# A change to a kernel

A Trainium2 kernel in Tile. Each change is traced through the code before it is run; then its result is given, and at the end why.

## The inputs

From the reference program:

~~~python
D_MODEL = 1024
BATCH = 1
SEQ = 256
DEPTH = 1
GRID_W = 64
CTX_LEN = 256
N_HEADS_M = 4
HEAD_DIM_M = 128
W_M = N_HEADS_M * HEAD_DIM_M
N_HEADS_H = 4
HEAD_DIM_H = 128
W_H = N_HEADS_H * HEAD_DIM_H
CONV_K = 3
CHUNK_M = 64
CHUNK_H = 32
N_EXPERTS = 32
TOP_K = 4
D_EXPERT = D_MODEL
SWIGLU_LIMIT = 7.0
SWIGLU_ALPHA = 1.702
MOE_BLOCK = 256
EPS = 1e-6
SPLIT_SIZES = (2 * W_M, W_M, W_M, W_H, W_H, W_H, 2 * W_H, D_MODEL, D_MODEL, 4 * N_HEADS_M)
SPLIT_POINTS = tuple(np.cumsum(SPLIT_SIZES)[:-1].tolist())
N_IN = int(sum(SPLIT_SIZES))
kernel_name = 'hybrid_mlstm_hgrn2_moe_dit'
_drawn_inputs = setup_inputs
def setup_inputs(seed: int = 0) -> dict:
    key = jax.random.key(seed)
    ks = jax.random.split(key, 32)
    nrm = jax.random.normal
    D, F, E, H = D_MODEL, D_EXPERT, N_EXPERTS, N_HEADS_M
    i_bias = 0.1 * nrm(ks[10], (DEPTH, 2, H))
    f_bias = 3.0 + 3.0 * jax.random.uniform(ks[11], (DEPTH, 2, H))
    b_in = jnp.concatenate([0.02 * nrm(ks[12], (DEPTH, N_IN - 4 * H)),
                            jnp.concatenate([i_bias, f_bias], axis=1).reshape(DEPTH, 4 * H)], axis=-1)
    return {
        'x': nrm(ks[0], (BATCH, SEQ, D)),
        'c': nrm(ks[1], (BATCH, D)),
        'ctx': nrm(ks[2], (BATCH, CTX_LEN, D)),
        'c_ctx': nrm(ks[3], (D,)),
        'w_ada': 0.5 * D ** -0.5 * nrm(ks[4], (DEPTH, D, 6 * D)),
        'b_ada': 0.02 * nrm(ks[5], (DEPTH, 6 * D)),
        'norm_mix_pre': 1.0 + 0.05 * nrm(ks[6], (DEPTH, D)),
        'norm_mix_post': 1.0 + 0.05 * nrm(ks[7], (DEPTH, D)),
        'norm_ffn_pre': 1.0 + 0.05 * nrm(ks[8], (DEPTH, D)),
        'norm_ffn_post': 1.0 + 0.05 * nrm(ks[9], (DEPTH, D)),
        'w_in': D ** -0.5 * nrm(ks[13], (DEPTH, D, N_IN)),
        'b_in': b_in,
        'conv_w': (CONV_K * CONV_K) ** -0.5 * nrm(ks[14], (DEPTH, CONV_K, CONV_K, 2 * W_M)),
        'lb_raw': 0.1 * nrm(ks[15], (DEPTH + 1, 2, W_H)),
        'm_norm': 1.0 + 0.05 * nrm(ks[16], (DEPTH, W_M)),
        'h_norm': 1.0 + 0.05 * nrm(ks[17], (DEPTH, W_H)),
        'w_pa': W_M ** -0.5 * nrm(ks[18], (DEPTH, W_M, D)),
        'w_pb': W_H ** -0.5 * nrm(ks[19], (DEPTH, W_H, D)),
        'w_out': D ** -0.5 * nrm(ks[20], (DEPTH, D, D)),
        'w_router': D ** -0.5 * nrm(ks[21], (DEPTH, D, E)),
        'b_router': 0.01 * nrm(ks[22], (DEPTH, E)),
        'w_gu': D ** -0.5 * nrm(ks[23], (DEPTH, E, D, 2 * F)),
        'b_gu': 0.02 * nrm(ks[24], (DEPTH, E, 2 * F)),
        'w_dn': F ** -0.5 * nrm(ks[25], (DEPTH, E, F, D)),
        'b_dn': 0.02 * nrm(ks[26], (DEPTH, E, D)),
    }
def setup_inputs(seed=0):
    import zlib
    import numpy as np
    out = dict(_drawn_inputs(seed))
    spreads = {}
    factors = {'norm_ffn_post': 3.786, 'lb_raw': 8.0, 'b_router': 4.083, 'b_gu': 8.0, 'b_dn': 8.0}
    for name, (base, spread) in spreads.items():
        noise = np.random.default_rng([zlib.crc32(name.encode()), seed]).standard_normal(out[name].shape)
        drawn = base * np.exp(spread * noise) if base else spread * noise
        out[name] = __import__('jax').numpy.asarray(drawn.astype(out[name].dtype))
    for name, factor in factors.items():
        out[name] = (out[name] * factor).astype(out[name].dtype)
    return out
~~~

## The kernel

This version passes the check below. Parts that the changes do not touch are left out, as marked.

~~~python
from contextlib import ExitStack
import concourse.bass as bass
import concourse.tile as tile
from concourse import mybir
from concourse._compat import with_exitstack
F32 = mybir.dt.float32
F32R = mybir.dt.float32r
BF = mybir.dt.bfloat16
I32 = mybir.dt.int32
U32 = mybir.dt.uint32
AF = mybir.ActivationFunctionType
OP = mybir.AluOpType
AX = mybir.AxisListType
PSUM = bass.MemoryType.PSUM
P = 128
D = 1024
KB = 8
T = 256
NTOK = 512
HM = 4
E = 32
CAP = 64
# ... lines 23 to 44 left out
        same = s // (2 * b) == t // (2 * b)
# ... lines 46 to 54 left out
def layer_kernel(ctx: ExitStack, tc, x, ctxt, w_ada, b_ada, n_mix_post, n_ffn_post, w_in, b_in, w_pa, w_pb, w_out,
                 w_router, b_router, w_gu, b_gu, w_dn, b_dn, consts, vecs, out, dbg=None):
# ... lines 57 to 60 left out
    w_gu, b_gu, w_dn, b_dn = w_gu[0], b_gu[0], w_dn[0], b_dn[0]
    def show(name, ap):
        if dbg is not None and name in dbg:
            nc.gpsimd.dma_start(dbg[name], ap)
    def pool(name, space=None, stack=ctx):
        kw = {} if space is None else {"space": space}
        return stack.enter_context(tc.tile_pool(name=name, bufs=1, reuse_waits="tile", **kw))
# ... lines 68 to 71 left out
    ident = cp.tile([P, P], F32, name="ident")
# ... lines 73 to 75 left out
    iot = cp.tile([P, CAP], F32, name="iot")
# ... lines 77 to 82 left out
    bgu = cp.tile([P, 512], F32, name="bgu")
# ... lines 84 to 94 left out
    hmh = keep.tile([P, 4 * 512], F32, name="hmh")
# ... lines 96 to 98 left out
    px = pool("px", PSUM)
# ... lines 100 to 169 left out
    banks = []
# ... lines 171 to 218 left out
        nc.scalar.activation(dst, src, AF.Ln, bias=eps, scale=1.0 / n)
# ... lines 220 to 231 left out
    def after(instructions):
        stack = ExitStack()
        for i_ in () if in_order else instructions:
            stack.enter_context(tc.issue_after(i_.ins))
        return stack
# ... lines 237 to 249 left out
    def tokens_T(toks, chunks=(0, 1)):
        for i in chunks:
            for g in range(2):
# ... lines 253 to 255 left out
                dst = xs[:, 4 * g:4 * g + 4, i * P:(i + 1) * P]
# ... lines 257 to 260 left out
    def modulate(r, ks=range(KB)):
# ... lines 262 to 293 left out
    def ada_b(i, between=lambda: None):
# ... lines 295 to 299 left out
        col = lambda c0: cols[:, c0 + 2 * i:c0 + 2 * i + 2][:, None, :].to_broadcast([P, 2, 2])
# ... lines 301 to 306 left out
    def first_mm(u, i):
# ... lines 308 to 440 left out
    def hgrn_head(h):
        q = hqT[:, h]
        rl = (h, 4 + h)
# ... lines 444 to 446 left out
        G = hq_.tile([P, 2, T], F32, name="G", tag="G_", bufs=1)
# ... lines 448 to 458 left out
        ks = hq_.tile([P, T], F32, name="ks", tag="ks", bufs=1)
        nc.gpsimd.tensor_tensor(ks, kk[rl[0]][:, 0:T], kk[rl[1]][:, 0:T], op=OP.add)
        yield
        for d in range(2):
# ... lines 463 to 472 left out
            first, last = (0, 1) if d == 0 else (1, 0)
# ... lines 474 to 508 left out
        for ch in range(2):
# ... lines 510 to 521 left out
        for ch in range(2):
# ... lines 523 to 539 left out
        for ch in range(2):
# ... lines 541 to 601 left out
        for dst, base, col in ((gi, 0, 0), (gf, 64, 1)):
# ... lines 603 to 657 left out
    def mlstm_head(h):
# ... lines 659 to 661 left out
        for ch in range(2):
            nc.tensor.matmul(sA[:, ch], kT[:, h, T + ch * P:T + (ch + 1) * P], qT[:, h], start=True, stop=True)
        for ch in range(2):
# ... lines 665 to 672 left out
        W = []
# ... lines 674 to 691 left out
        for tch in range(2):
# ... lines 693 to 709 left out
            dst = h_m[:, tch, h * P:(h + 1) * P]
            nc.vector.tensor_scalar(dst, o[:, 0, 0:P], dn2[:, 0:1], None, op0=OP.mult)
            nc.vector.scalar_tensor_tensor(dst, o[:, 1, 0:P], dn2[:, 1:2], dst, op0=OP.mult, op1=OP.add)
# ... lines 713 to 715 left out
    def late_pool():
# ... lines 717 to 722 left out
        L["mo"], L["hg"] = L["moh"][:, 0], L["moh"][:, 1]
        L["ga"], L["gb"] = (xr[:, i * 2 * D:(i + 1) * 2 * D].rearrange("p (k t) -> p k t", t=T) for i in range(2))
        L["g1n"] = lp.tile([P, D], F32, name="g1n")
# ... lines 726 to 730 left out
        for hf in range(2):
# ... lines 732 to 738 left out
    def router_columns():
        t = psm.tile([P, 4, P], F32, name="s2t", tag="tr", bufs=1)
        ji = lambda a: a.rearrange("p (j i) -> p j i", j=2)
        for hf, rows_, dst in ((0, slice(64, 128, 32), s2c), (1, slice(0, 64, 32), a2c)):
            for i in range(4):
                nc.tensor.transpose(t[:, i], ada_sb[:, hf, i * P:(i + 1) * P], ident)
            nc.vector.tensor_copy(ji(dst), t[:, :, rows_].rearrange("p i j -> p j i"))
        nc.vector.scalar_tensor_tensor(a2c, a2c, 1.0, cols[:, N_FFN:N_FFN + KB], op0=OP.add, op1=OP.mult)
        b = psm.tile([P, E], F32, name="sbp", tag="tr", bufs=1)
        for k in range(KB):
            nc.tensor.matmul(b, s2c[:, k:k + 1].to_broadcast([P, P]), wr_sb[:, k], start=(k == 0), stop=(k == KB - 1))
        nc.vector.tensor_add(br_sb, br_sb, b)
        nc.vector.tensor_tensor(wr_sb, wr_sb, a2c[:, :, None].to_broadcast([P, KB, E]), op=OP.mult)
    def ada_rows():
        router_columns()
        dr = tc.dram_tile([8, 512], F32, name="dr")
        for hf in range(2):
            nc.sync.dma_start(dr[4 * hf:4 * hf + 4, :], ada_sb[0:P:32, hf])
        for i, dst, vec in ((0, L["g1n"], n_mix_post[0]), (3, g2n, n_ffn_post[0])):
            nc.sync.dma_start(dst, bass.AP(tensor=dr.tensor, offset=dr.offset + 1024 * i, ap=[[0, P], [1, D]]))
            nrm = M["mp"].tile([P, D], F32, name="nrm", tag="wt1")
            nc.sync.dma_start(nrm, bcast_rows(vec, D))
            nc.vector.tensor_mul(dst, dst, nrm)
    def ev_gate(n, c0, blk):
        def ev(b):
            nc.scalar.activation(L[n][:, blk], b[:, 0:T], AF.Identity, bias=bi(c0 + blk * P))
        return ev
    units = []
    def unit(load, run, before=None, after_=None):
# ... lines 768 to 803 left out
    def head_norms():
        step(100)
        gmo, ghg, gga = (L[n] for n in ("mo", "hg", "ga"))
# ... lines 807 to 815 left out
        with after(exps[-8:] + [ex]):
# ... lines 817 to 823 left out
        for i, (src, gate, nrm) in enumerate(((h_m, gmo, MN), (h_h, ghg, HN))):
            for h in range(HM):
                tr = psm.tile([P, 2, P], F32, name="tra", tag="A", bufs=2)
                for ch in range(2):
                    sl = src[:, ch, h * P:(h + 1) * P]
                    nc.vector.tensor_scalar(sl, sl, hss[:, 8 * i + 4 * ch + h:8 * i + 4 * ch + h + 1], None, op0=OP.mult)
                    nc.tensor.transpose(tr[:, ch], sl, ident)
# ... lines 831 to 833 left out
                nc.scalar.copy(hi[:, h], gate[:, h])
                nc.vector.tensor_sub(lo[:, h], gate[:, h], hi[:, h].bitcast(F32))
    sg3 = []
    first = True
    for c0, n, cnt_ in ((HG, "hg", 2), (MO, "mo", 2), (GA, "ga", 4), (GB, "gb", 4)):
        for cc in range(cnt_):
            unit(win(c0 + 256 * cc), blocks_T(T, ev_gate(n, c0, 2 * cc), ev_gate(n, c0, 2 * cc + 1)),
                 to_late if first else head_norms if (n, cc) == ("gb", 2) else None)
            first = False
# ... lines 843 to 846 left out
    def small_loads():
# ... lines 848 to 853 left out
        for dst, c0 in ((tri, C_TRI), (idb, C_ID), (iot, C_IOT), (ecol, C_ROW)):
            nc.gpsimd.tensor_copy(dst, tmp[:, c0:c0 + dst.shape[-1]])
        nc.sync.dma_start(wr_sb, w_router.rearrange("(k p) e -> p k e", p=P))
        nc.sync.dma_start(br_sb, bcast_rows(b_router, E))
        nc.sync.dma_start(bgu, b_gu.rearrange("e (j f) -> (e j) f", f=512))
    first_ev = [ev_hq(j) for j in range(4)] + [ev_conv(0, False), ev_conv(1, False)]
    with tc.manual_schedule():
        in_order.append(True)
        nxt = split(units[1][0](), nc.gpsimd)
# ... lines 863 to 879 left out
    hq_ = hg2.enter_context(tc.tile_pool(name="hq_", bufs=1, side="right", reuse_waits="tile"))
# ... lines 881 to 889 left out
    pts = px.tile([P, 4, P], F32, name="pts", tag="xp")
    nc.vector.memset(pts, 0.0)
    moe = ExitStack()
    wr1 = wr2 = None
    NR = 9
    order = [0, 1, 2, 8, 6, 5, 4, 7, 3]
# ... lines 896 to 902 stand in the diff
        i = order[(n_chunk[0] - 1) % len(order)]
        return (wr1 if i < 3 else wr2 if i < 8 else fxh).tile([P, 4096], dtype, name="wc", tag=f"c{i}")
    def rows_of(w, e, r0, n):
        a = w[e, r0:r0 + n * P, :] if type(e) is int else w[bass.ds(e, 1), r0:r0 + n * P, :].rearrange("o r f -> (o r) f")
        return a.rearrange("(k p) f -> p k f", p=P)
    def load_gu(e, i, fill=True):
        t = chunk().rearrange("p (k f) -> p k f", k=2)
        part = lambda j, n=1: nc.sync.dma_start(t[:, j:j + n], rows_of(w_gu, e, (2 * i + j) * P, n))
# ... lines 911 to 919 left out
    gu_first = []
    mraw = [None, None]
    def first_gu(i, j):
        if len(gu_first) <= i:
            first_loads[i] = load_gu(turn[0], i, False)
            gu_first.append(first_loads[i][0])
# ... lines 926 to 939 left out
    for i, u in enumerate(units[1:], 1):
# ... lines 941 to 943 left out
        cur, nxt = nxt, prep(units[i + 1] if i + 1 < len(units) else (lambda: mraw[0],))
        for j, blk in enumerate(u[1](*cur)):
            blk()
            for _ in range(rest_at.get((i, j), 0)):
                next(rest)
            if len(convs) > 2 or i > 0 and convs:
                with after(mods[-1:]):
                    convs.pop(0)()
            step(2 if work and len(work) <= 2 or i > 11 else 1)
            for f, *args in load_at.get((i, j), ()):
                if not gu_first:
# ... lines 955 to 959 left out
                    rl = pool("rl", stack=moe)
                    hb0, hb2 = (rl.tile([P, 2, D], BF, name=n) for n in ("hb0", "hb2"))
# ... lines 962 to 964 left out
        if i == 1:
            with after(sig[-1:] + tps[-1:]):
# ... lines 967 to 971 left out
    mcur = nxt
    gga, ggb = L["ga"], L["gb"]
    aT = [(L["aT"][:, 0, i], L["aT"][:, 1, i]) for i in range(2)]
    hand = tc.manual_schedule()
    hand.__enter__()
    yh, yl = (xl.rearrange("p k t -> p (k t)")[:, i * 2 * D:(i + 1) * 2 * D].rearrange("p (k t) -> p k t", t=T)
              for i in range(2))
    wo = [None] * 4
    def split_out(q_, hl_, eng, w):
        nc.scalar.copy(hl_[0], w)
        eng.tensor_tensor(hl_[1], w, hl_[0].bitcast(F32), op=OP.subtract)
        wo[q_] = [a.rearrange("p (k f) -> p k f", k=KB) for a in hl_]
    def low_part(blk):
        nc.vector.tensor_sub(yl[:, blk], gga[:, blk], yh[:, blk].bitcast(F32))
    t, load_part = load_gu(turn[1], 0, False)
    gu_second = [t]
    def parts_of(blks):
        for blk in blks:
            nc.scalar.copy(yh[:, blk], gga[:, blk])
        for blk in blks:
            low_part(blk)
    def load_out(q_, t):
        nc.sync.dma_start(t.rearrange("p (k f) -> p k f", k=KB),
                          w_out[:, 256 * q_:256 * q_ + 256].rearrange("(k p) f -> p k f", p=P))
    for n_ in range(4):
        q_, i = divmod(n_, 2)
        if n_ < 3:
            mnxt = prep(((lambda: mraw[1], merges[2], lambda: hmh)[n_],))
# ... lines 1000 to 1005 left out
        elif n_ == 1:
            merges[3](hmh)
        elif n_ == 2:
# ... lines 1009 to 1013 left out
            load_out(3, hmh)
# ... lines 1015 to 1017 left out
        blks = [slice(4 * q_ + 2 * j2, 4 * q_ + 2 * j2 + 2) for j2 in range(2)]
        for j2, blk in enumerate(blks):
            b = mm_bank()
            for j in range(2):
                cs_ = slice((2 * j2 + j) * P, (2 * j2 + j + 1) * P)
# ... lines 1023 to 1033 left out
    split_out(3, split_tiles(), nc.gpsimd, hmh)
    halves_ = [slice(512 * hf, 512 * hf + 512) for hf in range(2)]
# ... lines 1036 to 1038 left out
    hb1 = ada_sb.rearrange("p a b -> p (a b)").bitcast(BF).rearrange("p (c d) -> p c d", c=2)
    lsum = ada_sb[:, 1, 256:320].rearrange("p (c e) -> p c e", c=2)
    toks_ = [slice(ch * P, (ch + 1) * P) for ch in range(2)]
    banks_ = {}
    def terms(ch, q_, part, ks):
        b = banks_.setdefault((ch, q_ // 2), None)
        if b is None:
            b = banks_[ch, q_ // 2] = mm_bank()
        l, r = ((0, 0), (1, 0), (0, 1))[part]
        for k in ks:
            nc.tensor.matmul(b[:, (q_ % 2) * 256:(q_ % 2) * 256 + 256], (yh, yl)[l][:, k, toks_[ch]], wo[q_][r][:, k],
                             start=(part == 0 and k == 0), stop=(part == 2 and k == KB - 1), skip_group_check=True)
    def leave(ch, hf, between=lambda: None):
        b = banks_[ch, hf]
        nc.scalar.activation(h2[:, ch, halves_[hf]], b, AF.Square, accum_out=ys2[:, ch, hf:hf + 1])
        end = between()
        nc.vector.tensor_mul(ybuf[:, ch, halves_[hf]], b, L["g1n"][:, halves_[hf]])
        return end
    def first_norm(ch):
        r1 = yss[:, ch:ch + 1]
        nc.vector.tensor_add(r1, ys2[:, ch, 0:1], ys2[:, ch, 1:2])
        return rstd_begin(r1, r1, D)
    def residual(ch, hf):
        hs_, r1 = halves_[hf], yss[:, ch:ch + 1]
        nc.vector.scalar_tensor_tensor(x1[:, ch, hs_], ybuf[:, ch, hs_], r1, x1[:, ch, hs_], op0=OP.mult, op1=OP.add)
    def second_norm(ch):
        r2 = yss[:, 2 + ch:3 + ch]
        nc.vector.tensor_add(r2, xs2[:, ch, 0:1], xs2[:, ch, 1:2])
        return rstd_begin(r2, r2, D)
# ... lines 1068 to 1071 left out
        for ch in range(2):
            terms(ch, 0, part, six)
    for ch in range(2):
# ... lines 1075 to 1077 left out
        for ch in range(2):
# ... lines 1079 to 1081 left out
    for q_ in (2, 3):
        for part in range(3):
            terms(0, q_, part, range(KB))
    end1 = leave(0, 1, lambda: first_norm(0))
    for q_ in (2, 3):
        for part in range(3):
            terms(1, q_, part, range(KB))
    end1()
    for hf in range(2):
# ... lines 1091 to 1093 left out
    xT = [[hmh[:, g * 512:(g + 1) * 512].rearrange("p (k t) -> p k t", t=P) for g in range(2)] for ch in range(2)]
    trT = ada_sb[:, 1, 0:2 * P]
    lsum = ada_sb[:, 1, 256:320].rearrange("p (c e) -> p c e", c=2)
    lg = rl.tile([P, 2, E], F32, name="lg")
    top = rl.tile([P, 2, 8], F32, name="top")
    idx = rl.tile([P, 2, 8], U32, name="idx")
    idf = rl.tile([P, 2, 8], F32, name="idf")
    mbf = rl.tile([P, 2, E], BF, name="mbf")
    R = rl.tile([P, 2, E], F32, name="R")
    cnt = rl.tile([P, E], I32, name="cnt")
    cmax = rl.tile([P, 1], I32, name="cmax")
    eq = hmh[:, 1792:2048].rearrange("p (c j e) -> p c j e", c=2, j=4)
    oh0 = hmh[:, 1024:1088].bitcast(BF).rearrange("p (c s) -> p c s", c=2)
    hb = [hb0, hb1, hb2]
    big = hmh[:, 1152:1216].rearrange("p (c e) -> p c e", c=2)
    lgs = [None, None]
    def turned(ch, g):
        tr = psm.tile([P, 4, P], F32, name="trr", tag="A", bufs=2)
        for k in range(4):
            nc.tensor.transpose(tr[:, k], x1[:, ch, (4 * g + k) * P:(4 * g + k + 1) * P], ident)
        return tr
    def logits(ch):
        lT = psm.tile([P, P], F32, name="lT", tag="O", bufs=1)
        for g in range(2):
            for k in range(4):
                nc.tensor.matmul(lT[32 * k:32 * k + 32], wr_sb[:, 4 * g + k], xT[ch][g][:, k], start=(g == 0),
                                 stop=(g == 1), skip_group_check=True)
        return lT
    def logits_back(ch, lT):
        l_sb = trT[:, ch * P:(ch + 1) * P]
        nc.scalar.copy(l_sb, lT)
        lgs[ch] = psm.tile([P, 4, E], F32, name="lgs", tag="tr", bufs=1)
        nc.tensor.transpose(lgs[ch].rearrange("p k e -> p (k e)"), l_sb, ident)
    def select(ch):
        nc.vector.tensor_reduce(lsum[:, ch], lgs[ch].rearrange("p k e -> p e k"), AX.X, OP.add)
        nc.vector.scalar_tensor_tensor(lg[:, ch], lsum[:, ch], yss[:, 2 + ch:3 + ch], br_sb, op0=OP.mult, op1=OP.add)
        nc.vector.max(top[:, ch], lg[:, ch])
        nc.vector.max_index(idx[:, ch], top[:, ch], lg[:, ch])
        nc.vector.tensor_copy(idf[:, ch], idx[:, ch])
        nc.vector.tensor_tensor(eq[:, ch], ecol[:, None, :].to_broadcast([P, 4, E]),
# ... lines 1134 to 1150 stand in the diff
        nc.vector.tensor_add(R[:, ch], rk[:, ch], big[:, ch])
        nc.vector.tensor_scalar(oh0[:, ch], iot, R[:, ch, turn[0]:turn[0] + 1], None, op0=OP.is_equal)
    def part(i, ch, hf, eng=nc.scalar):
        d, h, x_, r2 = hb[i][:, ch, halves_[hf]], h2[:, ch, halves_[hf]], x1[:, ch, halves_[hf]], yss[:, 2 + ch:3 + ch]
        if i == 2:
            eng.tensor_tensor(d, h, hb1[:, ch, halves_[hf]], op=OP.subtract)
        elif i == 1:
            nc.scalar.copy(d, h)
        else:
            nc.scalar.activation(d, x_, AF.Identity, scale=r2)
    def rest(ch, hf, eng):
        h, x_, r2, h0 = h2[:, ch, halves_[hf]], x1[:, ch, halves_[hf]], yss[:, 2 + ch:3 + ch], hb0[:, ch, halves_[hf]]
        if eng is nc.vector:
# ... lines 1164 to 1167 left out
    def first_tokens(ch):
        for i in range(3):
            for k in range(KB):
                nc.tensor.matmul(xp[:, k], hb[i][:, ch, k * P:(k + 1) * P], oh0[:, ch],
                                 start=(ch == 0 and i == 0 and k == 0), stop=(ch == 1 and i == 2), skip_group_check=True)
    def modulated(xg, xp):
        for k in range(KB):
            nc.scalar.activation(xg[:, k], xp[:, k], AF.Identity, scale=a2c[:, k:k + 1], bias=s2c[:, k:k + 1])
# ... lines 1176 to 1179 left out
    pb = pool("pb", PSUM, moe)
    nc.scalar.copy(xT[0][0], t00)
    nc.scalar.copy(xT[0][1], t01)
# ... lines 1183 to 1195 left out
    nc.scalar.copy(xT[1][1], t11)
    part(0, 0, 1)
    rest(0, 1, nc.gpsimd)
    lT = logits(1)
    logits_back(1, lT)
    select(0)
    end2()
# ... lines 1203 to 1209 stand in the diff
    part(0, 1, 1)
    part(1, 0, 1)
    part(2, 0, 0, nc.gpsimd)
    part(2, 0, 1, nc.gpsimd)
    token_slots(0)
    nc.tensor.matmul(rk[:, 1], onb, mbf[:, 0], start=True, stop=False)
    nc.tensor.matmul(rk[:, 1], tri, mbf[:, 1], start=False, stop=True)
# ... lines 1217 to 1225 left out
    xg = hmh[:, 0:512].rearrange("p (k c) -> p k c", k=KB)
    modulated(xg, xp)
    for ch in range(2):
        nc.tensor.matmul(rk[:, 2], onb, mbf[:, ch], start=(ch == 0), stop=(ch == 1))
    nc.vector.tensor_copy(big[:, 0], rk[:, 2])
    L["stack"].close()
    front.close()
    wr2 = rpool("wr2", moe)
    for i in range(3, 8):
        wr2.tile([P, 4096], F32, name="wc", tag=f"c{i}")
    rt = mo = rpool("rt", moe)
    scr = rt.tile([P, 2048], F32, name="scr")
    tw = rt.tile([P, 2, 4], F32, name="tw")
    tsm = rt.tile([P, 2], F32, name="tsm")
    shape = [P, 2, 4, E]
    wsel = rl.tile([P, 2, E], F32, name="wsel")
    wT = scr[:, 1536:1792]
    bdn = scr[:, 1792:2048]
    cmf, nk, emf, mk, mk64 = (hmh[:, c:c + E] for c in (1728, 1760, 1216, 1248, 1280))
    t8, i8, mf, im = hmh[:, 1312:1320], hmh[:, 1320:1328].bitcast(U32), hmh[:, 1328:1330], hmh[:, 1332:1336]
# ... lines 1246 to 1254 stand in the diff
    nc.vector.max_index(i8, t8, cmf)
    nc.vector.tensor_copy(mf[:, 0:1], i8[:, 0:1])
    nc.vector.tensor_scalar(mk, ecol, mf[:, 0:1], None, op0=OP.is_equal)
    nc.vector.tensor_scalar(nk, mk, -1.0, 1.0, op0=OP.mult, op1=OP.add)
    nc.vector.tensor_mul(emf, ecol, nk)
    nc.vector.scalar_tensor_tensor(emf, mk, float(EH), emf, op0=OP.mult, op1=OP.add)
    nc.vector.tensor_copy(emf[:, EH:EH + 1], mf[:, 0:1])
    nc.vector.tensor_copy(emi, emf)
    def exchanged(dst, src):
        nc.vector.tensor_tensor(t2, src, mk[:, None, :].to_broadcast([P, 2, E]), op=OP.mult)
        nc.vector.tensor_reduce(mf, t2, AX.X, OP.add)
        nc.vector.tensor_tensor(t2, src, nk[:, None, :].to_broadcast([P, 2, E]), op=OP.mult)
        for ch in range(2):
            nc.vector.scalar_tensor_tensor(dst[:, ch, 0:E], mk, src[:, ch, EH:EH + 1], t2[:, ch], op0=OP.mult, op1=OP.add)
        nc.vector.tensor_copy(dst[:, :, EH], mf)
        nc.vector.tensor_scalar(dst[:, :, E], mf, -float(CAP) if dst is Rv else 0.0, None, op0=OP.add)
    exchanged(Rv, R)
    nc.vector.tensor_scalar(mk64, mk, float(CAP), float(CAP), op0=OP.mult, op1=OP.add)
# ... lines 1273 to 1276 left out
    for ch in range(2):
        nc.vector.tensor_tensor(R[:, ch], R[:, ch], mk64, op=OP.subtract)
    id4, pk4 = (a.rearrange("p (e j) -> p e j", j=4) for a in (ident, pk))
    t4 = hmh[:, 1536:1536 + P].rearrange("p (e j) -> p e j", j=4)
    m4 = mk[:, :, None].to_broadcast([P, E, 4])
    nc.vector.tensor_tensor(t4, id4, m4, op=OP.mult)
# ... lines 1283 to 1289 stand in the diff
        nc.scalar.activation(tw[:, ch], top[:, ch, 0:4], AF.Exp, bias=tsm[:, ch:ch + 1])
    nc.vector.tensor_reduce(tsm, tw, AX.X, OP.add)
    nc.vector.reciprocal(tsm, tsm)
    for ch in range(2):
        nc.vector.tensor_scalar(tw[:, ch], tw[:, ch], tsm[:, ch:ch + 1], None, op0=OP.mult)
# ... lines 1295 to 1301 stand in the diff
    pm = moe.enter_context(tc.tile_pool(name="pm", bufs=1, space=PSUM, side="right", reuse_waits="tile"))
    acc = h2
    hm4 = [hmh[:, i * 512:(i + 1) * 512] for i in range(4)]
    wT4 = wT.rearrange("p (c j e) -> p c j e", c=2, j=4)
    def weights_T():
        wtp = pm.tile([P, T], F32, name="wtp", tag="sc", bufs=2)
        for ch in range(2):
            nc.tensor.transpose(wtp[:, ch * P:(ch + 1) * P], wT4[:, ch].rearrange("p j e -> p (j e)"), ident)
        nc.vector.tensor_copy(wT, wtp)
    def bias_mm(q_, bank):
        b = bank.rearrange("p (c f) -> p c f", c=2)
        ps_ = slice(32 * q_, 32 * q_ + 32)
        for ch in range(2):
            nc.tensor.matmul(b[:, ch], wT[ps_, ch * P:(ch + 1) * P], bdn[ps_], start=True, stop=True)
        return b
    def sum_bias(q_, b):
        dst = acc[:, :, 256 * q_:256 * q_ + 256]
        nc.vector.tensor_add(dst, dst, b)
    def load_gus(e, last=False):
        gu = []
        while len(gu) < 4:
            t, part_ = load_gu(e, len(gu), False)
            if last:
                part_(0)
                part_(1)
            else:
                part_(0, 2)
            gu.append(t)
# ... lines 1330 to 1339 stand in the diff
            for ch in range(2):
                for part in hb:
                    nc.tensor.matmul(xp[:, k], part[:, ch, k * P:(k + 1) * P], oh[:, ch], start=(i == 0), stop=(i == 5))
                    i += 1
        if n < CAP:
            xg = scr[:, 1536:1536 + KB * n].rearrange("p (k c) -> p k c", k=KB)
# ... lines 1346 to 1373 stand in the diff
            nc.vector.tensor_scalar(g[:, c_], banks[0][:, c_], 7.0, None, op0=OP.min)
            nc.scalar.activation(s[:, c_], g[:, c_], AF.Sigmoid, scale=1.702)
        for c_ in cols_:
            nc.vector.tensor_scalar(u[:, c_], banks[1][:, c_], 7.0, -7.0, op0=OP.min, op1=OP.max)
# ... lines 1378 to 1387 stand in the diff
            for j in js:
                nc.tensor.transpose(tp[:, j].rearrange("p g c -> p (g c)"), u[:, j * P:(j + 1) * P], ident)
# ... lines 1390 to 1435 stand in the diff
        for ch in range(2):
            for hf in range(2):
                ps_ = slice(64 * hf, 64 * hf + 64)
                p_, t = ((pm, "sc"), (pm, "sc"), (pb, "pu"), (pb, "dn"))[2 * ch + hf]
                s = p_.tile([P, 512], F32, name="sc", tag=t, bufs=1 + (t == "sc"))
                for i in range(2):
                    nc.tensor.matmul(s, ohT[ps_, ch * P:(ch + 1) * P], ys[i][ps_], start=(i == 0), stop=(i == 1))
                dst = acc[:, ch, hf * 512:hf * 512 + 512]
                nc.vector.scalar_tensor_tensor(dst, s, wv[:, ch, e:e + 1], dst, op0=OP.mult, op1=OP.add)
                nc.scalar.activation(s, dst, AF.Square, accum_out=yss[:, 2 * ch + hf:2 * ch + hf + 1])
# ... lines 1446 to 1453 stand in the diff
        if what == "second":
            gu_second.append(load_gu(turn[1], len(gu_second)))
        elif what == "down":
            first_dn.append(load_dn(turn[0], len(first_dn)))
# ... lines 1458 to 1522 stand in the diff
    with tc.If(most > 0):
        for e in turn:
            with tc.If(nc.values_load(cnt[0:1, e:e + 1], min_val=0, max_val=T) > 0):
# ... lines 1526 to 1532 stand in the diff
    for ch in range(2):
        for hf in range(2):
            hs_ = slice(512 * hf, 512 * hf + 512)
            nc.vector.scalar_tensor_tensor(x1[:, ch, hs_], acc[:, ch, hs_], r[:, ch:ch + 1], x1[:, ch, hs_], op0=OP.mult,
                                           op1=OP.add)
            nc.sync.dma_start(out[ch * P:(ch + 1) * P, hs_], x1[:, ch, hs_])
    estack.pop().close()
    moe.close()
_INS = ["x", "ctx", "w_ada", "b_ada", "norm_mix_post", "norm_ffn_post", "w_in", "b_in", "w_pa", "w_pb", "w_out", "w_router",
        "b_router", "w_gu", "b_gu", "w_dn", "b_dn"]
# ... lines 1543 to 1557 left out
def kernel(**inputs):
# ... lines 1559 to 1568 left out
    for i, (shape, dtype) in enumerate(_OUTS):
# ... lines 1570 to 1575 left out
~~~

## The check

Each version is built for the chip and then run in the instruction-level simulator with its race detector on. The run must end, and the outputs must be finite and agree with the reference within bounds. A version can fail by a data race, a semaphore race, a deadlock, NaN or inf, wrong values, a read of memory that it has not written, or a refusal by the build. The simulator fills memory that was never written with NaN and refuses most reads of bytes that still belong to an earlier tile. Tile gives a tile its slot at its first write; tiles of one tag take their slots in the order in which the code first writes them, while other ready work may be reordered; a deadlock over slots is found when the kernel is built.

## Change 1, to the kernel above

~~~diff
--- before.py
+++ after.py
@@ -896,7 +896,8 @@
     n_chunk = [0]
     NE = 4
     turn = [(e + E // 2) % E for e in range(E)]
-    HV = 3
+    HV = 12
+    HD = 3
     EH = turn[HV]
     def chunk(dtype=F32):
         n_chunk[0] += 1
@@ -1134,17 +1135,18 @@
                                 idf[:, ch, 0:4, None].to_broadcast([P, 4, E]), op=OP.is_equal)
         with nc.allow_low_precision("sums of at most one 1"):
             nc.vector.tensor_reduce(mbf[:, ch], eq[:, ch].rearrange("p j e -> p e j"), AX.X, OP.add)
-    pick = [ident]
-    def biases(e, n=CAP):
+    def biases(e, n=CAP, parts=None):
         G = P // n
         W = D // G
         banks = [p_.tile([P, 512], F32, name=t, tag=t, bufs=1 + (t == "sc"))[:, 0:W]
                  for p_, t in (((pb, "pg"), (pb, "pu")) if n == CAP else ((pb, "dn"), (pm, "sc")))]
+        sel, parts = parts if parts else (pk, (bhi, blo))
         for u in range(2):
-            for g in range(G):
-                j, c0 = divmod(D * u + W * g, 512)
-                nc.tensor.matmul(banks[u][n * g:n * g + n, :], pick[0][:, 4 * e + j:4 * e + j + 1].to_broadcast([P, n]),
-                                 bgu[:, c0:c0 + W], start=True, stop=False, skip_group_check=True)
+            for i, b in enumerate(parts):
+                for g in range(G):
+                    j, c0 = divmod(D * u + W * g, 512)
+                    nc.tensor.matmul(banks[u][n * g:n * g + n, :], sel[:, 4 * e + j:4 * e + j + 1].to_broadcast([P, n]),
+                                     b[:, c0:c0 + W], start=(i == 0), stop=False, skip_group_check=True)
         return banks
     def token_slots(ch):
         nc.vector.tensor_scalar(big[:, ch], mbf[:, ch], -BIG, BIG, op0=OP.mult, op1=OP.add)
@@ -1203,7 +1205,7 @@
     rk = psm.tile([P, 3, E], F32, name="rk", tag="O", bufs=1)
     xp = px.tile([P, KB, CAP], F32, name="xp", tag="xp")
     nc.tensor.matmul(rk[:, 0], tri, mbf[:, 0], start=True, stop=True)
-    banks = biases(turn[0])
+    banks = biases(turn[0], parts=(ident, (bgu,)))
     select(1)
     part(1, 0, 0)
     part(0, 1, 0)
@@ -1246,9 +1248,9 @@
     emi = rl.tile([P, E], I32, name="emi")
     Rv = rl.tile([P, 2, E + 1], F32, name="Rv")
     wv = rl.tile([P, 2, E + 1], F32, name="wv")
-    pk = rl.tile([P, P], F32, name="pk")
+    pk = rl.tile([P, P], F32R, name="pk")
     t2 = hmh[:, 1664:1728].rearrange("p (c e) -> p c e", c=2)
-    early = slice(turn[0], turn[0] + HV)
+    early = slice(turn[0], turn[0] + HD)
     nc.vector.tensor_copy(cmf, big[:, 0])
     nc.vector.memset(cmf[:, early], 0.0)
     nc.vector.max(t8, cmf)
@@ -1283,7 +1285,7 @@
     nc.vector.tensor_reduce(im, t4.rearrange("p e j -> p j e"), AX.X, OP.add)
     nc.vector.tensor_tensor(pk4, id4, nk[:, :, None].to_broadcast([P, E, 4]), op=OP.mult)
     nc.vector.tensor_tensor(t4, id4[:, EH:EH + 1].to_broadcast([P, E, 4]), m4, op=OP.mult)
-    nc.vector.tensor_add(pk, pk, hmh[:, 1536:1536 + P])
+    nc.vector.tensor_add(pk, pk.bitcast(F32), hmh[:, 1536:1536 + P])
     nc.vector.tensor_copy(pk4[:, EH], im)
     nc.vector.tensor_scalar(tsm, top[:, :, 0], -1.0, None, op0=OP.mult)
     for ch in range(2):
@@ -1295,7 +1297,9 @@
     nc.vector.tensor_tensor(eq, eq, tw[:, :, :, None].to_broadcast(shape), op=OP.mult)
     nc.vector.tensor_reduce(wsel, eq.rearrange("p c j e -> p c e j"), AX.X, OP.add)
     exchanged(wv, wsel)
-    hand.__exit__(None, None, None)
+    bhi, blo = hmh[:, 1536:2048].bitcast(F32R), bgu.bitcast(F32R)
+    nc.scalar.copy(bhi, bgu)
+    nc.vector.tensor_sub(blo, bgu, bhi.bitcast(F32))
     show("R", R.rearrange("p a b -> p (a b)"))
     show("wsel", wsel.rearrange("p a b -> p (a b)"))
     pst.close()
@@ -1330,10 +1334,12 @@
         return gu
     def load_dns(e, last=False):
         return [load_dn(e, i, 1 if last and i else 4) for i in range(2)]
-    def gather(e, n=CAP, at=0, R=Rv):
-        oh = mo.tile([P, 2, n], BF, name="oh", tag=f"oh{n}", bufs=2 if n == CAP else 1)
+    def selection(col, n=CAP, R=Rv):
+        oh = mo.tile([P, 2, n], BF, name="oh", tag="oh", bufs=2)
         for ch in range(2):
-            nc.vector.tensor_scalar(oh[:, ch], iot[:, 0:n], R[:, ch, e:e + 1], None, op0=OP.is_equal)
+            nc.vector.tensor_scalar(oh[:, ch], iot[:, 0:n], R[:, ch, col:col + 1], None, op0=OP.is_equal)
+        return oh
+    def gather(oh, n=CAP, at=0):
         xp = px.tile([P, KB, n], F32, name="xp", tag="xp")
         for k in range(KB):
             i = 0
@@ -1346,28 +1352,27 @@
         else:
             xg = hm4[at % 2].rearrange("p (k c) -> p k c", k=KB)
         modulated(xg, xp)
-        return xg, slots(oh, n)
+        return xg
     def slots(oh, n=CAP):
         op_ = pm.tile([P, T], BF, name="op_", tag="ot")
         for ch in range(2):
             for g in range(P // n):
                 nc.tensor.transpose(op_[n * g:n * g + n, ch * P:(ch + 1) * P], oh[:, ch], idb)
-        ohT = mo.tile([P, T], F32R, name="ohT", tag=f"ohT{n}", bufs=2 if n == CAP else 1)
+        ohT = mo.tile([P, T], F32R, name="ohT", tag="ohT", bufs=2)
         nc.vector.tensor_copy(ohT, op_)
         return ohT
-    gu_mm = []
-    def gate_up(e, banks, gu, xg, n=CAP, between=(), last=False):
+    def products(banks, gu, xg, ks, n=CAP):
         G = P // n
         W = D // G
-        for k in range(KB):
-            if k in between:
-                between[k]()
+        for k in ks:
             rows_ = gu[k // 2][k % 2] if type(gu[k // 2]) is list else gu[k // 2][:, k % 2]
             for u in range(2):
                 for g in range(G):
                     c0 = D * u + W * g
-                    gu_mm[:] = [nc.tensor.matmul(banks[u][n * g:n * g + n, :], xg[:, k], rows_[:, c0:c0 + W],
-                                                 start=False, stop=(k == KB - 1), skip_group_check=True)]
+                    nc.tensor.matmul(banks[u][n * g:n * g + n, :], xg[:, k], rows_[:, c0:c0 + W],
+                                     start=False, stop=(k == KB - 1), skip_group_check=True)
+    def gated(banks, n=CAP, last=False):
+        W = D * n // P
         g, u, s = [scr[:, 512 * i:512 * i + W] for i in range(3)]
         cols_ = [slice(0, W)] if not last else [slice(0, W // 2), slice(W // 2, W)]
         for c_ in cols_:
@@ -1378,10 +1383,10 @@
             nc.vector.scalar_tensor_tensor(u[:, c_], u[:, c_], 1.0, g[:, c_], op0=OP.add, op1=OP.mult)
             nc.vector.tensor_mul(u[:, c_], u[:, c_], s[:, c_])
         return u
-    def act_steps(u, n=CAP, parts=2, at=0):
+    def act_steps(u, n=CAP, parts=2):
         G = P // n
         J = KB // G
-        aT_ = hm4[2 if n == CAP else 3][:, 256 * at:256 * at + J * P].rearrange("p (j g c) -> p j g c", j=J, g=G)
+        aT_ = hm4[2][:, 0:J * P].rearrange("p (j g c) -> p j g c", j=J, g=G)
         tp = pm.tile([P, J, G, n], F32, name="tpa", tag="tpa")
         for i in range(parts):
             js = range(i * J // parts, (i + 1) * J // parts)
@@ -1390,46 +1395,55 @@
             js = slice(js[0], js[-1] + 1)
             nc.scalar.activation(aT_[:, js], tp[:, js], AF.Identity)
             yield aT_
-    def act_T(u, n=CAP, at=0):
-        return next(act_steps(u, n, 1, at))
+    def act_T(u, n=CAP):
+        return next(act_steps(u, n, 1))
     ys = [mo.tile([P, 512], F32R, name=f"ys{i}") for i in range(2)]
-    def down_mm(dn, aT_, hf, n=CAP):
-        G = P // n
-        J = KB // G
-        b = pb.tile([P, 512], F32, name="dn", tag="dn")
-        for j in range(J):
-            for g in range(G):
-                i = J * g + j
-                nc.tensor.matmul(b[n * g:n * g + n, :], aT_[:, j, g], dn[i // 4][:, i % 4, hf * 512:hf * 512 + 512],
-                                 start=(j == 0), stop=(j == J - 1), skip_group_check=True)
+    def two_parts(b):
         nc.scalar.copy(ys[0], b)
         nc.vector.tensor_sub(ys[1], b, ys[0].bitcast(F32))
-    def scatter(e, ohT, hf, first=False, wsel=wv):
-        for ch in range(2):
-            s = pm.tile([P, 512], F32, name="sc", tag="sc", bufs=2)
-            for i in range(2):
-                nc.tensor.matmul(s, ohT[:, ch * P:(ch + 1) * P], ys[i], start=(i == 0), stop=(i == 1))
-            dst = acc[:, ch, hf * 512:hf * 512 + 512]
-            if first:
-                nc.vector.tensor_scalar(dst, s, wsel[:, ch, e:e + 1], None, op0=OP.mult)
-            else:
-                nc.vector.scalar_tensor_tensor(dst, s, wsel[:, ch, e:e + 1], dst, op0=OP.mult, op1=OP.add)
-    def more_slots(e, gu, dn, first):
-        if first:
-            nc.vector.tensor_scalar(R[:, :, e], R[:, :, e], -float(first), None, op0=OP.add)
-        xg, ohT = gather(e, 32, R=R)
-        aT_ = act_T(gate_up(e, biases(e, 32), gu, xg, 32), 32)
-        for hf in range(2):
-            down_mm(dn, aT_, hf, 32)
-            scatter(e, ohT, hf, wsel=wsel)
-    def down_last(dn, aT_):
-        b = pb.tile([P, 512], F32, name="dnl", tag="pg")
+    def down(dn, aT_, tag="dn"):
+        b = pb.tile([P, 512], F32, name="dnl", tag=tag)
         for g in range(2):
             for j in range(4):
                 for hf in range(2):
                     nc.tensor.matmul(b[64 * hf:64 * hf + 64, :], aT_[:, j, g], dn[g][:, j, hf * 512:hf * 512 + 512],
                                      start=(g == 0 and j == 0), stop=(g == 1 and j == 3), skip_group_check=True)
         return b
+    def scatter(col, ohT, ch, first=False):
+        s = [pm.tile([P, 512], F32, name="sc", tag="sc", bufs=2) for hf in range(2)]
+        for i in range(2):
+            for hf in range(2):
+                ps_ = slice(64 * hf, 64 * hf + 64)
+                nc.tensor.matmul(s[hf], ohT[ps_, ch * P:(ch + 1) * P], ys[i][ps_], start=(i == 0), stop=(i == 1))
+        for hf in range(2):
+            dst = acc[:, ch, hf * 512:hf * 512 + 512]
+            if first:
+                nc.vector.tensor_scalar(dst, s[hf], wv[:, ch, col:col + 1], None, op0=OP.mult)
+            else:
+                nc.vector.scalar_tensor_tensor(dst, s[hf], wv[:, ch, col:col + 1], dst, op0=OP.mult, op1=OP.add)
+    def more_slots(e, gu, dn, first):
+        n = 32
+        if first:
+            nc.vector.tensor_scalar(R[:, :, e], R[:, :, e], -float(first), None, op0=OP.add)
+        oh = selection(e, n, R)
+        xg, ohT = gather(oh, n), slots(oh, n)
+        banks = biases(e, n, (ident, (bhi.bitcast(F32), blo.bitcast(F32))))
+        products(banks, gu, xg, range(KB), n)
+        aT_ = act_T(gated(banks, n), n)
+        for hf in range(2):
+            b = pb.tile([P, 512], F32, name="dn", tag="dn")
+            for j in range(2):
+                for g in range(4):
+                    i = 2 * g + j
+                    nc.tensor.matmul(b[n * g:n * g + n, :], aT_[:, j, g], dn[i // 4][:, i % 4, hf * 512:hf * 512 + 512],
+                                     start=(j == 0), stop=(j == 1), skip_group_check=True)
+            two_parts(b)
+            for ch in range(2):
+                s = pm.tile([P, 512], F32, name="sc", tag="sc", bufs=2)
+                for i in range(2):
+                    nc.tensor.matmul(s, ohT[:, ch * P:(ch + 1) * P], ys[i], start=(i == 0), stop=(i == 1))
+                dst = acc[:, ch, hf * 512:hf * 512 + 512]
+                nc.vector.scalar_tensor_tensor(dst, s, wsel[:, ch, e:e + 1], dst, op0=OP.mult, op1=OP.add)
     def scatter_last(e, b, ohT, ys):
         estack.append(exp_table([nc.scalar.copy(ys[0], b)]))
         nc.vector.tensor_sub(ys[1], b, ys[0].bitcast(F32))
@@ -1446,8 +1460,7 @@
                 (nc.vector if ch == 1 and hf else nc.gpsimd).tensor_tensor(dst, dst, g2n[:, hf * 512:hf * 512 + 512], op=OP.mult)
     def count(src, engines=mybir.ALL_ENGINES):
         return nc.values_load(src, engines=engines, min_val=0, max_val=T + CAP)
-    nxt = xg, slots(oh0)
-    prev = None
+    ohT = slots(oh0)
     gu_first.append([scr, xr[:, 2 * D:4 * D]])
     first_dn = []
     for what in ("second", "second", 0, "second", "down", 1, "down"):
@@ -1458,65 +1471,62 @@
         else:
             nc.sync.dma_start(gu_first[3][what], w_gu[turn[0], (6 + what) * P:(7 + what) * P, :])
     loaded = [(gu_first, first_dn), (gu_second, load_dns(turn[1]))]
-    pick[0] = pk
     visits = [(e, e) for e in turn]
     visits.insert(HV + 1, (EH, E))
     NV = len(visits)
+    prev = None
+    xgs, ohs, ohTs = {0: xg}, {}, {0: ohT}
     for n, (e, col) in enumerate(visits):
         final = n == NV - 1
         if n >= 2 and col < E:
-            number = e if n < HV else nc.values_load(emi[0:1, e:e + 1], engines=[mybir.EngineType.SP], min_val=0, max_val=E - 1)
+            number = e if n < HD else nc.values_load(emi[0:1, e:e + 1], engines=[mybir.EngineType.SP], min_val=0, max_val=E - 1)
             loaded.append((load_gus(number, final), load_dns(number, final)))
         elif n >= 2:
             loaded.append(loaded[-1])
         gu, dn = loaded[n]
-        xg, ohT = nxt
-        between = {}
-        if final:
-            nc.gpsimd.tensor_copy(wT4, wsel.unsqueeze(2).to_broadcast([P, 2, 4, E]))
-        if prev:
-            pcol, pdn, pu, paT, pohT = prev
-            def first_half():
-                if not paT:
-                    paT.append(act_T(pu))
-                down_mm(pdn, paT[0], 0)
-            def second_half():
-                scatter(pcol, pohT, 0, n == 1)
-                down_mm(pdn, paT[0], 1)
-            k = 1 if n > 1 else 4
-            between = {k: first_half, k + 1: second_half}
-            if final:
-                parts = []
-                def early_bias():
-                    for q_ in range(2):
-                        sum_bias(q_, bias_mm(q_, pm.tile([P, 512], F32, name="b", tag="sc", bufs=2)))
-                        parts.append(None)
-                between = {0: lambda: (weights_T(), early_bias(), first_half()), 2: second_half, 4: lambda: scatter(pcol, pohT, 1)}
         if final:
             most = nc.values_load(cmax[0:1, 0:1], min_val=-2 * CAP, max_val=T)
-            with tc.manual_schedule():
-                u = gate_up(e, banks, gu, xg, between=between, last=True)
-                spare = [p_.tile([P, 512], F32, name="b", tag=t, bufs=1 + (t == "sc")) for p_, t in ((pm, "sc"), (pm, "sc"), (px, "xp"), (pb, "dn"))]
-                for aT_ in act_steps(u):
-                    if len(parts) < 4:
-                        parts.append(bias_mm(len(parts), spare[len(parts)]))
-                for q_ in range(2, 4):
-                    sum_bias(q_, parts[q_])
-                y = down_last(dn, aT_)
-            break
-        u = gate_up(e, banks, gu, xg, between=between)
-        if n == 0:
-            first_mm = list(gu_mm)
-        with after(first_mm):
-            nxt = gather(visits[n + 1][1], at=n + 1)
-        if prev:
-            scatter(pcol, pohT, 1, n == 1)
+            nc.gpsimd.tensor_copy(wT4, wsel.unsqueeze(2).to_broadcast([P, 2, 4, E]))
         if n == NE:
             for q_ in range(4):
                 nc.gpsimd.dma_start(bdn[32 * q_:32 * q_ + 32], b_dn[:, 256 * q_:256 * q_ + 256])
-        banks = biases(visits[n + 1][0])
-        prev = (col, dn, u, [act_T(u)] if n == NV - 2 else [], ohT)
-    pick[0] = ident
+        if prev:
+            pcol, pdn, pu = prev
+            aT_ = act_T(pu)
+            banks = biases(e)
+            if final:
+                weights_T()
+                for q_ in range(2):
+                    sum_bias(q_, bias_mm(q_, pm.tile([P, 512], F32, name="b", tag="sc", bufs=2)))
+            two_parts(down(pdn, aT_))
+        products(banks, gu, xgs[n], range(0, 2))
+        if prev:
+            scatter(pcol, ohTs[n - 1], 0, n == 1)
+        if n == 0:
+            ohs[1] = selection(visits[1][1])
+        if n + 2 < NV:
+            ohs[n + 2] = selection(visits[n + 2][1])
+        products(banks, gu, xgs[n], range(2, 3))
+        if prev:
+            scatter(pcol, ohTs[n - 1], 1, n == 1)
+        if n == 0:
+            xgs[1] = gather(ohs[1], at=1)
+        if not final:
+            ohTs[n + 1] = slots(ohs[n + 1])
+        products(banks, gu, xgs[n], range(3, KB))
+        u = gated(banks, last=final)
+        if final:
+            spare = [p_.tile([P, 512], F32, name="b", tag=t, bufs=1 + (t == "sc")) for p_, t in ((px, "xp"), (pb, "dn"))]
+            for q_, aT_ in enumerate(act_steps(u)):
+                spare[q_] = bias_mm(2 + q_, spare[q_])
+            for q_ in range(2):
+                sum_bias(2 + q_, spare[q_])
+            y = down(dn, aT_, "pg")
+            break
+        if n + 2 < NV:
+            xgs[n + 2] = gather(ohs[n + 2], at=n + 2)
+        prev = (col, dn, u)
+    hand.__exit__(None, None, None)
     y_slot = chunk(F32R)
     ys_last = [y_slot[:, i * 512:i * 512 + 512] for i in range(2)]
     order = [order[n % NR] for n in range(6 * E, 6 * E + NR - 3)]
@@ -1526,7 +1536,7 @@
                 gu, dn = [load_gu(e, i) for i in range(4)], [load_dn(e, i) for i in range(2)]
                 for i in range((T - CAP) // 32):
                     more_slots(e, gu, dn, 32 if i else 0)
-    scatter_last(turn[-1], y, ohT, ys_last)
+    scatter_last(turn[-1], y, ohTs[NV - 1], ys_last)
     r = yss[:, 4:6]
     nc.vector.tensor_reduce(r, yss[:, 0:4].rearrange("p (c h) -> p c h", c=2), AX.X, OP.add)
     rstd_of(r, r, D)
~~~

### Trace

1. Hunks in order.
   - `HV = 12`, `HD = 3`: `EH` becomes `turn[12]` = 28, was 19.
   - `biases`: takes `(sel, parts)`, loops over bias parts, `start=(i == 0)`; banks `pg`/`pu` or `dn`/`sc`.
   - First call passes `(ident, (bgu,))`.
   - `pk` becomes F32R; `early` uses `HD`; `tensor_add` reads `pk.bitcast(F32)`.
   - `hand.__exit__` moves behind the visit loop; `bhi` in `hmh[:, 1536:2048]`, `blo` over `bgu`.
   - `gather` splits into `selection`, `gather`, `slots`; tags `oh`, `ohT` shared by both sizes, two slots.
   - `gate_up` splits into `products` and `gated`; `act_steps` uses `hm4[2]` only.
   - `down` gives one bank, `scatter` works by `ch` on two 64-row halves; `more_slots` is written out.
   - The loop is reordered, `xgs`/`ohs`/`ohTs` keep tiles; `scatter_last` takes `ohTs[NV - 1]`.

2. Expert exchange. `turn` is 16..31, 0..15. `early` = 16:19, the three loaded by literal number: `number = e if n < HD`. At n=2, e=18 is literal; at n=3, e=19 comes from `emi`. The chosen expert m is never 16..18, so a position whose data are exchanged is always loaded through `emi`. `emf` puts 28 at m and m at 28; `Rv`, `wv` and `pk4` are exchanged by the same `mk`/`EH`. With m=28, `mk` hits `EH` itself and the copied `mf` and `im` give 28 back. Consistent.

3. Second visit of the heavy expert. `visits.insert(13, (28, 32))`, NV=33. Before n=13 `loaded` has 13 entries, so `loaded[-1]` is entry 12, e=28. Column 32 of `Rv` is `mf - CAP`. `biases(e)` uses 28, in range of `pk`'s 128 columns. Right.

4. Weight slots. Nine slots, six chunks an expert. Loading chunks 6x..6x+5 reuses those of 6x-9..6x-4: the previous-but-one expert's last three and the previous one's gu 0..2. At n=5 the load precedes `down(pdn, aT_)` in the code; does it displace `pdn`? Chunks 28 and 29 are outside 21..26, so no. At n=14 the expert of ordinal 13 displaces 69..74, while the heavy expert's dn chunks are 76, 77. They survive until `down` at n=14, and its gu finished at n=13.

5. `load_dns(turn[1])` now stands inside the hand-ordered region. Before it: three chunks of `gu_first`, four of `gu_second`, two of `first_dn` = 9. The next two take `order[0]` and `order[1]`, slots of `gu_first[0..1]`, whose matmuls appear later in the code. Does that lock up? The load sits on the SP queue and waits for PE; visit 0's products need only loads issued earlier on SP, among them both halves of `gu_first[3]`. No cycle between queues. Would the builder want a single global order instead? The passing hand region holds `logits_back(1, lT)` followed by `select(0)`: `lgs[1]` takes tag `tr` with `bufs=1` before the vector read of `lgs[0]` is traced. That shape builds, so order there is by engine.

6. `oh` slots. n=0 writes `ohs[1]` and `ohs[2]`; `ohs[1]` is last read by `slots(ohs[1])` at n=0, `ohs[2]` by `gather` at the end of n=0 and `slots` at n=1. n=1 writes `ohs[3]` in the slot of `ohs[1]`. Middle n=13: `ohs[15]` replaces `ohs[13]`, whose last read was at n=12. n=31 makes no selection but turns `ohs[32]`. Two slots suffice.

7. `ohT` slots. `ohTs[0]` and `ohTs[1]` fill both; at n=1 both scatters of `ohTs[0]` precede `slots(ohs[2])`. In `more_slots` `ohTs[32]` is still live for `scatter_last`. Repeated tiles need the other slot again and again; slots come from a free pool, and `ohTs[31]` and then each earlier `more_slots` tile free that one. A strict rotation would stick, but allocation takes what is free.

8. `xg` buffers. `xgs[0]` is `hm4[0]`, `xgs[1]` `hm4[1]`; `gather(ohs[n + 2], at=n + 2)` overwrites `hm4[n % 2]` after `products(..., range(3, KB))` of visit n was traced, so the write waits for those reads. `act_steps` writes columns 1024:1536; `oh0` there was read by `slots(oh0)` before, and `mk`, `emf` were consumed before the loop.

9. `bhi` covers 1536:2048. Inside it lie `t4`, `t2`, `cmf`, `nk` and `eq`. The last users are `exchanged(wv, wsel)` and the `eq` reduction, both before `nc.scalar.copy(bhi, bgu)`. No later write reaches `hm4[3]`: the n=32 path now takes `hm4[2]` for aT and `scr[:, 1536:1792]` for xg. `blo` overwrites `bgu` elementwise in place, after `biases(turn[0])`, a tracked read. `bhi + blo` keeps the bias to well within bounds.

10. Operand rules of the F32R bias. `pk` is written only through F32R views; `bhi`, `blo` too; values 0 and 1 are exact. The tail bitcasts the parts to F32 to match `ident`. The output of the second group is `banks[u][64:128]`, an F32R matmul in column tile 64. Is it legal? The Trainium skill's PSUM page says float32r matmuls force col_grp=0xf while clearing follows the quadrants written; it states no ban on an output start of 64. No F32R matmul with such an output is visible in the printed parts. This stays the open risk of a refusal. Clearing is sound: each g starts its own two quadrants once, and `blo` and products accumulate.

11. PSUM. px 1, pb `pg`/`pu`/`dn` 3, pm `sc` 2, `ot` 1, `tpa` 1: 8 banks. `biases(e)` at n takes `pg`/`pu` after `gated` of n-1 read them. `down` uses `dn`, which `two_parts` empties before the next visit. No shared tag waits on a later instruction of its own queue.

12. Scatter. `down` puts column half hf on rows 64hf..; `slots` makes two copies of the transposed selection, so `ohT[ps_]` and `ys[i][ps_]` match, K=64. The two row tiles write different tiles `s[0]`, `s[1]`, hence different banks; the Trainium skill's PSUM page forbids only row tiles in one bank at a time. When ch=1 reuses a bank the vector read of ch=0 comes between. `scatter_last` already has these F32R operands at rows 64:128.

13. First write of `acc`: at n=1, `first` is true for ch 0 and ch 1, both hf, covering all of `h2`; every later term adds. `ys` is rewritten at n only after both scatters of n-1 in the code.

14. `scr`: at n=0 it is weight rows k=6; `gated` writes 0:1536 after all products. `bdn` at n=4 writes 1792:2048, `wT4` at n=32 writes 1536:1792, both after its last read as weights. Last visit: `weights_T` precedes `bias_mm`; q 0,1 in `sc`, q 2,3 in `xp` and `dn`, whose last readers (`modulated`, `two_parts`) are already traced. `act_steps` yields twice, filling both spares; `down(..., "pg")` comes after both halves of aT. All four quarters are added once.

15. Removed pieces: `gu_mm`, `pick`, `nxt`, `first_mm = list(...)` have no printed remaining reader. `most` is loaded before the `If`; the lines that write `cmax` are left out.

16. Weighing: no race, stale read or wrong term was found. The riskiest new access is the F32R bias matmul into partitions 64:128, closed only by the absence of a stated ban; next is `load_dns(turn[1])` under hand order, closed by `logits_back(1, lT)` before `select(0)`. A pass is expected, with a build refusal as the main alternative.

Verdict before the run: it passes the check (chance of passing: 75 in 100).

### Result

The version deadlocked.

~~~text
DeadlockException: Deadlock detected!
Tile ohT_10425 (needed by I-10328, BassTileConditionalBlock from kernel.py::1533) is waiting for a slot of tag 'ohT' (without tag= or offset=, a tile's tag is its name) of pool 'rt' (bufs=2); only 1 of that tag's slots is held (by ohT_10118), but this control-flow block can't start until as many are free as its body uses.
If the tiles on a line above must be live at the same time, raise bufs= for their tag or give some of them another tag.
  line 1582, in kernel: with _tile.TileContext(nc) as tc:
~~~

## Trying a fix

The block at line 1533 is `with tc.If(most > 0)`. It cannot start: `ohT_10425` waits for tag `ohT` of pool `rt`, which has two slots, while `ohT_10118` holds one. The body evidently needs both: each expert makes (256 - 64) / 32 = 6 `more_slots` calls, each with its own `ohT`. The held tile fits `ohTs[32]`, written at n=31 and read by `scatter_last` behind the block, so neither can go first. The change set this off with `tag="ohT", bufs=2` for both sizes; step 7's free pool ignores that a block needs its slots before it starts. This repair keeps the tail's tiles off the held tile's tag; a third shared slot might just be used by the body too. `oh` is safe: `slots(ohs[32])` is its last read, at n=31.

~~~diff
--- before.py
+++ after.py
@@ -1359,5 +1359,5 @@
             for g in range(P // n):
                 nc.tensor.transpose(op_[n * g:n * g + n, ch * P:(ch + 1) * P], oh[:, ch], idb)
-        ohT = mo.tile([P, T], F32R, name="ohT", tag="ohT", bufs=2)
+        ohT = mo.tile([P, T], F32R, name="ohT", tag=f"ohT{n}", bufs=2 if n == CAP else 1)
         nc.vector.tensor_copy(ohT, op_)
         return ohT
~~~

The block then needs only the one slot of `ohT32`, which nothing outside holds; `ohTs[32]` keeps its slot of `ohT64` until `scatter_last`. Inside the block each tile is read out before the next is written, so one slot serves. The space is 256 × 4 = 1024 bytes a partition, which the passing kernel also spent. `y` keeps `pg`, a tag the body does not take. What remains is a fault hidden so far, chiefly the F32R bias matmul into partitions 64:128. Chance of passing: 77 in 100.

The patched version was refused by the build.

~~~text
DOES NOT COMPILE: [INTERNAL_ERROR] [NCC_INLA001] Unhandled exception with message: === BIR verification failed ===
Reason: Instruction output is consumed by FP32r matmult I-4776 but is not rounded to FP32r
Instruction: I-240
Opcode: TensorCopy
Instruction Source: (TensorCopy: I-240)Source Kernel "kernel:"File "kernel.py",line 258
Output index: 0
Argument AP:
Access Pattern: [[2048,128],[256,4],[1,128]]
Offset: 0
Memory Location: {hmh_96}@SB<0,42624>(128x8192)#Internal DebugInfo: <hmh_96||[128, 2048]>
[cut]
~~~

### A second try, on top of the first

The run shows the first fault gone: no deadlock is reported, and the build reaches a fault hidden behind it. The message, cut at its end, says that FP32r matmul I-4776 consumes `hmh` but I-240, a TensorCopy, wrote it unrounded. I-240's pattern starts at 0 and ends at column 3 × 256 + 127 = 895, so it misses `bhi` in 1536:2048: the rule evidently holds for the whole tile. `hmh[:, 1536:2048].bitcast(F32R)` set it off; `blo` on the DMA-filled F32 tile `bgu` is the same slip. Own F32R tiles would take 4 KiB more a partition, room nowhere shown. Bfloat16 views of F32 tiles already feed matmuls (`oh0`, `hb1`), so three bfloat16 parts, with a bfloat16 `pk` and `idb` in the tail, keep the split bias.

~~~diff
--- before.py
+++ after.py
@@ -1141,5 +1141,5 @@
         banks = [p_.tile([P, 512], F32, name=t, tag=t, bufs=1 + (t == "sc"))[:, 0:W]
                  for p_, t in (((pb, "pg"), (pb, "pu")) if n == CAP else ((pb, "dn"), (pm, "sc")))]
-        sel, parts = parts if parts else (pk, (bhi, blo))
+        sel, parts = parts if parts else (pk, (bhi, bmi, blo))
         for u in range(2):
             for i, b in enumerate(parts):
@@ -1249,5 +1249,5 @@
     Rv = rl.tile([P, 2, E + 1], F32, name="Rv")
     wv = rl.tile([P, 2, E + 1], F32, name="wv")
-    pk = rl.tile([P, P], F32R, name="pk")
+    pk = rl.tile([P, P], BF, name="pk")
     t2 = hmh[:, 1664:1728].rearrange("p (c e) -> p c e", c=2)
     early = slice(turn[0], turn[0] + HD)
@@ -1286,5 +1286,5 @@
     nc.vector.tensor_tensor(pk4, id4, nk[:, :, None].to_broadcast([P, E, 4]), op=OP.mult)
     nc.vector.tensor_tensor(t4, id4[:, EH:EH + 1].to_broadcast([P, E, 4]), m4, op=OP.mult)
-    nc.vector.tensor_add(pk, pk.bitcast(F32), hmh[:, 1536:1536 + P])
+    nc.vector.tensor_add(pk, pk, hmh[:, 1536:1536 + P])
     nc.vector.tensor_copy(pk4[:, EH], im)
     nc.vector.tensor_scalar(tsm, top[:, :, 0], -1.0, None, op0=OP.mult)
@@ -1298,7 +1298,10 @@
     nc.vector.tensor_reduce(wsel, eq.rearrange("p c j e -> p c e j"), AX.X, OP.add)
     exchanged(wv, wsel)
-    bhi, blo = hmh[:, 1536:2048].bitcast(F32R), bgu.bitcast(F32R)
+    bhi, bmi = (hmh[:, c:c + 256].bitcast(BF) for c in (1536, 1792))
+    blo, bres = bgu[:, 0:256].bitcast(BF), hmh[:, 512:1024]
     nc.scalar.copy(bhi, bgu)
-    nc.vector.tensor_sub(blo, bgu, bhi.bitcast(F32))
+    nc.vector.tensor_sub(bres, bgu, bhi)
+    nc.scalar.copy(bmi, bres)
+    nc.vector.tensor_sub(blo, bres, bmi)
     show("R", R.rearrange("p a b -> p (a b)"))
     show("wsel", wsel.rearrange("p a b -> p (a b)"))
@@ -1428,5 +1431,5 @@
         oh = selection(e, n, R)
         xg, ohT = gather(oh, n), slots(oh, n)
-        banks = biases(e, n, (ident, (bhi.bitcast(F32), blo.bitcast(F32))))
+        banks = biases(e, n, (idb, (bhi, bmi, blo)))
         products(banks, gu, xg, range(KB), n)
         aT_ = act_T(gated(banks, n), n)
~~~

No FP32r matmul reads `hmh`, `bgu` or `pk` any more, and the open risk of step 10 goes with it. Each part holds 512 values in 1 KiB; two fill 1536:2048, the third lies in `bgu` after its last F32 read. The residual uses 512:1024 before `gather(ohs[1], at=1)` fills it. Three parts keep about 24 bits, and 0 and 1 are exact. The new risk is an `idb` that is not a full bfloat16 identity, or another hidden fault. Chance of passing: 77 in 100.

The patched version passed the check.

The last run confirms that deadlock and refusal are both gone; the patched version was not run on a chip. The patch cures both faults. It gives up the F32R bias for three bfloat16 parts. No run judged the F32R `blo` on `bgu` alone, and the whole-tile rule remains an inference from one message. That `idb` is a full bfloat16 identity rests on left-out lines and its use in `slots`. Nothing printed shows that the inputs of the check enter `tc.If(most > 0)`, so the tail's selection by `idb` may have been built but not run.

## Why change 1 failed

Two rules decide the case. The earlier `tag=f"ohT{n}"`, with a separate single slot for n=32, protected these lines.

The second comes from the build's verifier: what a copy like I-240 writes for an FP32r matmul has to be written already rounded to FP32r, and a `bitcast` of an F32 tile does not make its other writers so. The refusal named a writer of columns that `bhi` does not cover, so rounding just the columns of the view was not enough here. Before the change the bias matmuls took `ident` or an F32 `pk` with the F32 `bgu`, so the rule did not bear on them. The deadlock stopped the build first and hid this.

On a chip. The build stops while the instructions are being ordered, so no program exists and nothing reaches a chip.

The trace in hindsight. Step 7 reached the right place and closed it wrongly. It saw that "`ohTs[32]` is still live for `scatter_last`" and then assumed "allocation takes what is free", one tile at a time. No printed line supported that for a conditional body, and the removed separate tag was the visible sign. Step 16 leaves the `ohT` slots out of its risks.

Step 10 looked at the F32R bias but checked the wrong end. It took it as enough that `bhi` and `blo` are written through F32R views, and weighed the output partitions 64:128. The refusal was about the producers of the operand. `hmh = keep.tile([P, 4 * 512], F32, name="hmh")` and the F32 load of `bgu` were printed, and the other F32R operands whose allocation is printed, such as `ys` and `ohT`, are tiles of that type. That a writer outside the view counts could not be read from the code. The question of partitions 64:128 was not judged by any run.

To carry over. When one tag serves the body of a `tc.If` and a tile live across it that the body does not use, subtract such tiles from `bufs`, and compare the rest with the slots that the whole body uses, here both, not with one tile at a time. When a change makes an operand F32R by `bitcast`, look at every writer of the underlying tile.
